# A change to a kernel

A Trainium2 kernel in Tile. Each change is traced through the code before it is run; then its result is given, and at the end why.

## The inputs

From the reference program:

~~~python
D_MODEL = 1024
BATCH = 1
SEQ = 512
DEPTH = 2
HG_HEADS = 4
HG_DIM = 64
HG_WIDTH = HG_HEADS * HG_DIM
HG_CHUNK = 64
ATT_HEADS = 4
ATT_DIM = 64
ATT_WIDTH = ATT_HEADS * ATT_DIM
IDX_HEADS = 8
IDX_DIM = 64
TOPK_MAX = 256
Q_BLOCK = 128
ROPE_THETA = 10000.0
SSM_HEADS = 8
SSM_HEADDIM = 64
SSM_WIDTH = SSM_HEADS * SSM_HEADDIM
SSM_GROUPS = 2
SSM_STATE = 128
SSM_CONV = 4
SSM_CHUNK = 128
CONV_CH = SSM_WIDTH + 2 * SSM_GROUPS * SSM_STATE
MIX_WIDTH = HG_WIDTH + ATT_WIDTH + SSM_WIDTH
IN_SPLITS = (HG_WIDTH, HG_WIDTH, HG_WIDTH, HG_WIDTH,
             ATT_WIDTH, ATT_DIM, ATT_DIM, IDX_HEADS * IDX_DIM, IDX_DIM, IDX_HEADS,
             SSM_WIDTH, CONV_CH, SSM_HEADS)
IN_WIDTH = (4 * HG_WIDTH + ATT_WIDTH + 2 * ATT_DIM + IDX_HEADS * IDX_DIM + IDX_DIM + IDX_HEADS
            + SSM_WIDTH + CONV_CH + SSM_HEADS)
D_FF = 2816
EPS = 1e-6
NEG_BIG = -1e30
kernel_name = "hybrid_hgrn2_dsa_ssd_macaron_adaln"
_drawn_inputs = setup_inputs
def setup_inputs(seed: int = 0) -> dict:
    key = jax.random.key(seed)
    ks = jax.random.split(key, 24)
    f32 = jnp.float32
    def nrm(k, shape, s):
        return jax.random.normal(k, shape, f32) * s
    x = nrm(ks[0], (BATCH, SEQ, D_MODEL), 1.0)
    c = nrm(ks[1], (BATCH, D_MODEL), 1.0)
    w_ada = nrm(ks[2], (DEPTH, D_MODEL, 9 * D_MODEL), 0.5 * D_MODEL ** -0.5)
    b_ada = nrm(ks[3], (DEPTH, 9 * D_MODEL), 0.02)
    norm_g = 1.0 + nrm(ks[4], (DEPTH, 3, D_MODEL), 0.05)
    w_ffn_gu = nrm(ks[5], (DEPTH, 2, D_MODEL, 2 * D_FF), D_MODEL ** -0.5)
    w_ffn_down = nrm(ks[6], (DEPTH, 2, D_FF, D_MODEL), D_FF ** -0.5)
    w_in = nrm(ks[7], (DEPTH, D_MODEL, IN_WIDTH), D_MODEL ** -0.5)
    w_out = nrm(ks[8], (DEPTH, MIX_WIDTH, D_MODEL), MIX_WIDTH ** -0.5)
    lb_logits = nrm(ks[9], (DEPTH, HG_WIDTH), 1.0)
    hg_norm_g = 1.0 + nrm(ks[10], (DEPTH, HG_WIDTH), 0.05)
    idx_k_norm_g = 1.0 + nrm(ks[11], (DEPTH, IDX_DIM), 0.05)
    idx_k_norm_b = nrm(ks[12], (DEPTH, IDX_DIM), 0.01)
    conv_w = nrm(ks[13], (DEPTH, SSM_CONV, CONV_CH), SSM_CONV ** -0.5)
    conv_b = nrm(ks[14], (DEPTH, CONV_CH), 0.01)
    dt0 = jnp.exp(jax.random.uniform(ks[15], (DEPTH, SSM_HEADS), f32, math.log(1e-3), math.log(1e-1)))
    dt_bias = dt0 + jnp.log(-jnp.expm1(-dt0))
    a_log = jnp.log(jax.random.uniform(ks[16], (DEPTH, SSM_HEADS), f32, 1.0, 16.0))
    d_skip = 1.0 + nrm(ks[17], (DEPTH, SSM_HEADS), 0.1)
    ssm_norm_g = 1.0 + nrm(ks[18], (DEPTH, SSM_WIDTH), 0.05)
    final_norm_g = 1.0 + nrm(ks[19], (D_MODEL,), 0.05)
    return {"x": x, "c": c, "w_ada": w_ada, "b_ada": b_ada, "norm_g": norm_g,
            "w_ffn_gu": w_ffn_gu, "w_ffn_down": w_ffn_down, "w_in": w_in, "w_out": w_out,
            "lb_logits": lb_logits, "hg_norm_g": hg_norm_g, "idx_k_norm_g": idx_k_norm_g,
            "idx_k_norm_b": idx_k_norm_b, "conv_w": conv_w, "conv_b": conv_b, "dt_bias": dt_bias,
            "a_log": a_log, "d_skip": d_skip, "ssm_norm_g": ssm_norm_g, "final_norm_g": final_norm_g}
def setup_inputs(seed=0):
    import zlib
    import numpy as np
    out = dict(_drawn_inputs(seed))
    spreads = {}
    factors = {'hg_norm_g': 7.421,
     'idx_k_norm_g': 8.0,
     'idx_k_norm_b': 8.0,
     'conv_b': 8.0,
     'd_skip': 3.173,
     'ssm_norm_g': 3.647}
    for name, (base, spread) in spreads.items():
        noise = np.random.default_rng([zlib.crc32(name.encode()), seed]).standard_normal(out[name].shape)
        drawn = base * np.exp(spread * noise) if base else spread * noise
        out[name] = __import__('jax').numpy.asarray(drawn.astype(out[name].dtype))
    for name, factor in factors.items():
        out[name] = (out[name] * factor).astype(out[name].dtype)
    return out
~~~

## The kernel

This version passes the check below. Parts that the changes do not touch are left out, as marked.

~~~python
import math
from contextlib import ExitStack
import numpy as np
import concourse.bacc as bacc
import concourse.bass as bass
import concourse.tile as tile
from concourse import mybir
from concourse.bass_utils import run_bass_kernel_spmd
F32 = mybir.dt.float32
F32R = mybir.dt.float32r
U8 = mybir.dt.uint8
AF = mybir.ActivationFunctionType
OP = mybir.AluOpType
AX = mybir.AxisListType
P = 128
D = 1024
S = 512
NF = D // P
NB = S // P
DEPTH = 2
DFF = 2816
NJ = DFF // P
EPS = 1e-6
NEG = -1e30
GONE = -3e38
TOPK = 128
IH = 8
AH = 4
SH = 8
WAHEAD = 3000
ZD, ZH, ZF = (0.0, 0.7), (0.0, 0.9), (0.0, 1.0)
SLOTS = {"H": 16, "A": 14, "B": 16, "C": 16}
WBUF = 3
NU = 18
DSPLIT = ((0, 6), (6, 11))
LEVELS = (64, 32, 16, 8, 4, 2, 1)
C_PERM, C_UP, C_LOW, C_NEG, C_COSF, C_SINF, C_COST, C_SINT, C_OH, C_END = (
    0, 128, 256, 384, 512, 1024, 1536, 1664, 1792, 1856)
V_BADA, V_NG, V_HGG, V_SSG, V_CW, V_CB, V_DS, V_END = 0, 72, 96, 98, 102, 134, 142, 146
R_KG, R_KB, R_DTB, R_ALOG, R_END = 0, 64, 128, 136, 144
def body(nc, tc, A):
    ctx = ExitStack()
    with ctx:
        pool = lambda name, bufs, **kw: ctx.enter_context(tc.tile_pool(name=name, bufs=bufs, **kw))
        cp = pool("consts", 1)
        wp = pool("weights", 4)
        ap = pool("acts", 1)
        sp = pool("small", 2)
        pm = pool("psmm", 3, space=bass.MemoryType.PSUM)
        pq = pool("pssm", 2, space=bass.MemoryType.PSUM)
        V, ACT, PE, GP = nc.vector, nc.scalar, nc.tensor, nc.gpsimd
        def act(tag, name, dt=F32, shape=(P, S)):
            return ap.tile(list(shape), dt, name=name, tag="act" + tag, bufs=SLOTS[tag])
        def mm(name, shape=(P, S)):
            return pm.tile(list(shape), F32, name=name, tag="mm")
        def sm(name, shape=(P, S)):
            return pq.tile(list(shape), F32, name=name, tag="sm", bufs=3)
        def hm(name, shape=(P, S)):
            return pq.tile(list(shape), F32, name=name, tag="hm", bufs=2)
        def blk(b):
            return slice(b * P, (b + 1) * P)
        with tc.high_priority(WAHEAD):
            ident = cp.tile([P, P], F32, name="ident")
            nc.sync.dma_start(ident, A["ident"])
            cT = cp.tile([P, NF], F32, name="cT")
            nc.sync.dma_start(cT, A["cT"])
            vec = [cp.tile([P, V_END], F32, name=f"vec{l}") for l in range(DEPTH)]
            nc.sync.dma_start(vec[0], A["vecs"][0])
            X = []
            for f in range(NF):
                t = cp.tile([P, S], F32, name=f"x{f}")
                nc.sync.dma_start(t, A["xT"][:, f, :])
                X.append(t)
        cst = cp.tile([P, C_END], F32, name="cst")
        perm = cst[:, C_PERM:C_PERM + P]
# ... lines 76 to 82 left out
        fng = cp.tile([P, NF], F32, name="fng")
        masks = cp.tile([P, len(LEVELS), NB * 64], U8, name="masks")
        lbl = cp.tile([P, DEPTH, 2], F32, name="lbl")
        rows = [cp.tile([P, R_END], F32, name=f"rows{l}") for l in range(DEPTH)]
        onehot = cp.tile([P, 8, 8], F32R, name="onehot")
        def late_constants():
            nc.sync.dma_start(cst, A["cst"])
            nc.sync.dma_start(vec[1], A["vecs"][1])
            nc.sync.dma_start(fng, A["fng"])
            nc.sync.dma_start(lbl, A["lbl"])
            for l in range(DEPTH):
                nc.sync.dma_start(rows[l], A["rows"][l])
            V.tensor_copy(onehot, cst[:, C_OH:C_OH + 64].rearrange("p (r c) -> p r c", r=8))
        ones = cp.tile([P, P], F32, name="ones")
        V.memset(ones, 1.0)
        mhalf = cp.tile([P, 16], F32, name="mhalf")
        V.memset(mhalf, -0.5)
        cond = cp.tile([P, NF], F32, name="cond")
        with tc.high_priority(WAHEAD):
            ACT.activation(cond, cT, AF.Silu)
        lbs = cp.tile([P, DEPTH, 2, 2], F32, name="lbs")
        def lower_bounds():
            w = cp.tile([P, 4, 2], F32, name="lbw")
            e0, e1, t0 = w[:, 0], w[:, 1], w[:, 2]
            V.tensor_tensor(t0, lbl[:, 0], lbl[:, 1], op=OP.max)
            V.tensor_tensor(e0, lbl[:, 0], t0, op=OP.subtract)
            V.tensor_tensor(e1, lbl[:, 1], t0, op=OP.subtract)
            ACT.activation(w[:, 0:2], w[:, 0:2], AF.Exp)
            V.tensor_add(t0, e0, e1)
            V.reciprocal(t0, t0)
            V.tensor_mul(e0, e0, t0)
            V.tensor_mul(e1, e1, t0)
            V.tensor_sub(lbs[:, 0, 0], e0, e0)
            V.tensor_add(t0, e0, e1)
            V.tensor_sub(lbs[:, 1, 0], t0, e0)
            for l in range(DEPTH):
                V.tensor_scalar(lbs[:, l, 1], lbs[:, l, 0], -1.0, 1.0, op0=OP.mult, op1=OP.add)
        mod = [cp.tile([P, NU, 4], F32, name=f"mod{l}") for l in range(DEPTH)]
        gsc = [cp.tile([P, 3, NF], F32, name=f"gsc{l}") for l in range(DEPTH)]
        gate_of = lambda l, i, f: mod[l][:, i * 6 + 4 + f // 4, f % 4:f % 4 + 1]
        shift_of = lambda l, i, f: mod[l][:, i * 6 + f // 2, 2 * (f % 2) + 1:2 * (f % 2) + 2]
        pending = []
        def ada_acc(l, u, first=False):
            acc = act("C", "adaacc")
            for k in range(NF):
                raw = act("C", "adaw")
                nc.sync.dma_start(raw, A["wada"][l, u, k])
                if k == 0:
                    V.tensor_scalar(acc, raw, cond[:, 0:1], None, op0=OP.mult)
                else:
                    V.scalar_tensor_tensor(acc, raw, cond[:, k:k + 1], acc, op0=OP.mult, op1=OP.add)
            if first:
                ps = sm("adaps", (P, 4))
                for c in range(4):
                    PE.matmul(ps[:, c:c + 1], acc[:, blk(c)], ones[:, 0:1], start=True, stop=True)
                ada_fin(l, u, ps)
                return
            hi, lo = act("C", "adahi", F32R), act("C", "adalo", F32R)
            ACT.activation(hi, acc, AF.Copy)
            V.tensor_sub(lo, acc, hi.bitcast(F32))
            pending.append((l, u, hi, lo))
        def ada_fin(l, u, ps):
            V.tensor_add(mod[l][:, u], ps, vec[l][:, V_BADA + 4 * u:V_BADA + 4 * u + 4])
            i, r = divmod(u, 6)
            if r < 4:
                o = V_NG + i * NF + 2 * r
                V.scalar_tensor_tensor(gsc[l][:, i, 2 * r:2 * r + 2], mod[l][:, u, 0:4:2], 1.0,
                                       vec[l][:, o:o + 2], op0=OP.add, op1=OP.mult)
            elif i != 1:
                V.tensor_scalar(mod[l][:, u], mod[l][:, u], 0.5, None, op0=OP.mult)
        def ada_flush():
            n = len(pending)
            if not n:
                return
            ps = sm("adaps")
            for r, (l, u, hi, lo) in enumerate(pending):
                PE.matmul(ps[:8], onehot[:, r], hi, start=r == 0, stop=False)
                PE.matmul(ps[:8], onehot[:, r], lo, start=False, stop=r == n - 1)
            row = act("C", "adarow")
            ACT.activation(row[:8], ps[:8], AF.Copy)
            pt = sm("adapt", (P, 4, 8))
            for c in range(4):
                PE.transpose(pt[:, c], row[:8, blk(c)], ident[:8, :8])
            for r, (l, u, hi, lo) in enumerate(pending):
                ada_fin(l, u, pt[:, :, r])
            pending.clear()
        def ada_side(items):
            for it in items:
                if it is None:
                    ada_flush()
                elif it == 0:
                    yield
                else:
                    if len(pending) >= 3:
                        ada_flush()
                    ada_acc(*it)
                    yield
        HS = S // 2
        half = lambda th: slice(th * HS, (th + 1) * HS)
        ssq_t = {}
        def sumsq(f, cols=slice(0, S)):
            if f == 0:
                ssq_t["t"] = act("C", "ssq")
                ACT.activation(ssq_t["t"], X[f], AF.Square)
                return
            if cols.start == 0:
                ssq_t["sq"] = act("C", "sq")
            sq = ssq_t["sq"][:, cols]
            ACT.activation(sq, X[f][:, cols], AF.Square)
            o = ssq_t["t"][:, cols]
            (GP if f < NF - 1 else V).tensor_add(o, o, sq)
        def rstd_rows(th, rb=None):
            ps = sm("msps", (P, 2))
            for b in range(2):
                PE.matmul(ps[:, b:b + 1], ssq_t["t"][:, blk(2 * th + b)], ones[:, 0:1], start=True, stop=True)
            rs = sp.tile([P, 2], F32, name="rs")
            V.tensor_scalar(rs, ps, 1.0 / D, EPS, op0=OP.mult, op1=OP.add)
            GP.tensor_tensor(rs, rs, mhalf[:, :2], op=OP.pow)
            if rb is None:
                rb = sm("rsb", (P, HS))
            for b in range(2):
                PE.transpose(rb[:, blk(b)], rs[:, b:b + 1].to_broadcast([P, P]), ident)
            return rb
        def norm(l, i):
            start = l == 0 and i == 0
            hh = [act("H", "hhi", F32R) for f in range(NF)]
            hl = [act("H", "hlo", F32R) for f in range(NF)]
            ada_flush()
            def scale(f, cols, rb):
                t = act("C", "ht", shape=(P, rb.shape[-1]))
                V.scalar_tensor_tensor(t, X[f][:, cols], gsc[l][:, i, f:f + 1], rb, op0=OP.mult, op1=OP.mult)
                sh = shift_of(l, i, f)
                hi, lo = hh[f][:, cols], hl[f][:, cols]
                ACT.activation(hi, t, AF.Identity, bias=sh)
                V.scalar_tensor_tensor(lo, t, sh, hi.bitcast(F32), op0=OP.add, op1=OP.subtract)
            if start:
                rb = sm("rsb")
                for th in range(2):
                    rstd_rows(th, rb[:, half(th)])
                for f in range(NF):
                    if f % 2 == 0 and f:
                        with tc.high_priority(WAHEAD):
                            ada_acc(0, f // 2, True)
                    scale(f, slice(0, S), rb)
                return hh, hl
            for th in range(2):
                rb = rstd_rows(th)
                for f in range(NF):
                    scale(f, half(th), rb)
            return hh, hl
        def weights(src, n):
            with tc.high_priority(WAHEAD):
                raw = wp.tile([P, n], F32, name="wraw", tag="wraw")
                nc.sync.dma_start(raw, src)
                hi = wp.tile([P, n], F32R, name="whi", tag="whi", bufs=WBUF)
                lo = wp.tile([P, n], F32R, name="wlo", tag="wlo", bufs=WBUF)
                ACT.activation(hi, raw, AF.Copy)
                V.tensor_sub(lo, raw, hi.bitcast(F32))
            return hi, lo
        def mm3(ps, wh, wl, xh, xl, first, last):
            PE.matmul(ps, wh, xh, start=first, stop=False)
            PE.matmul(ps, wh, xl, start=False, stop=False)
            PE.matmul(ps, wl, xh, start=False, stop=last)
        def ffn(l, w, side):
            i = 2 * w
            n = NJ // 2
            full = slice(0, S)
            start = l == 0 and i == 0
            gu = {}
            if start:
                gu[0] = [weights(A["wgu"][l, w, 0, g], 1024) for g in range(2)]
            hh, hl = norm(l, i)
            if start:
                late_constants()
            for hf in range(2):
                ah, al = [], []
                for jj in range(n):
                    j = hf * n + jj
                    wg, wu = gu.get(j) or [weights(A["wgu"][l, w, j, g], 1024) for g in range(2)]
                    pg, pu = mm("pg"), sm("pu")
                    if start and j == 0:
                        sched = [(k, full, x) for k in range(NF) for x in ((wg, pg), (wu, pu))]
                    elif j == 0:
                        sched = [(k, c, x) for c in (half(0), half(1)) for k in range(NF) for x in ((wg, pg), (wu, pu))]
                    else:
                        sched = [(k, full, x) for x in ((wg, pg), (wu, pu)) for k in range(NF)]
                    for k, c, ((wh, wl), ps) in sched:
                        mm3(ps[:, c], wh[:, blk(k)], wl[:, blk(k)], hh[k][:, c], hl[k][:, c], k == 0, k == NF - 1)
                    a = act("C", "a")
                    ACT.activation(a, pg, AF.Silu)
                    V.tensor_mul(a, a, pu)
                    hi, lo = act("A", "ahi", F32R), act("B", "alo", F32R)
                    ACT.activation(hi, a, AF.Copy)
                    V.tensor_sub(lo, a, hi.bitcast(F32))
                    ah.append(hi)
                    al.append(lo)
                    next(side, None)
                for f in range(NF):
                    pd = mm("pd")
                    ws = [weights(A["wdn"][l, w, hf, f, :, j0 * P:j1 * P], (j1 - j0) * P) for j0, j1 in DSPLIT]
                    tail = hf == 1 and f == NF - 1
                    for c in ((half(0), half(1)) if tail else (full,)):
                        for (wh, wl), (j0, j1) in zip(ws, DSPLIT):
                            for j in range(j0, j1):
                                mm3(pd[:, c], wh[:, blk(j - j0)], wl[:, blk(j - j0)], ah[j][:, c], al[j][:, c],
                                    j == 0, j == n - 1)
                        V.scalar_tensor_tensor(X[f][:, c], pd[:, c], gate_of(l, i, f), X[f][:, c],
                                               op0=OP.mult, op1=OP.add)
                        if hf == 1:
                            sumsq(f, c)
                    next(side, None)
            for _ in side:
                pass
        def bc(t, n, m):
            return t[:, :, None].to_broadcast([P, n, m])
        def mixer(l):
            hh, hl = norm(l, 1)
            vc, rw = vec[l], rows[l]
            def fm(c):
                wh, wl = weights(A["winF"][l, c], 1024)
                ps = mm("pf")
                for k in range(NF):
                    mm3(ps, wh[:, blk(k)], wl[:, blk(k)], hh[k], hl[k], k == 0, k == NF - 1)
                return ps
            def tm_group(name, n, kc, first=False):
                pp = [mm("pt", (P, 2, n)) for _ in range(2)]
                ps = [pp[b // 2][:, b % 2] for b in range(NB)]
                ws = [weights(A[name][l, q], kc * n) for q in range(NF // kc)]
                for bs in (((0, 1), (2, 3)) if first else (range(NB),)):
                    for kk in range(NF):
                        wh, wl = ws[kk // kc]
                        k = kk % kc
                        wk = slice(k * n, (k + 1) * n)
                        for b in bs:
                            o = ps[b]
                            first = kk == 0 and b % 2 == 0
                            last = kk == NF - 1 and b % 2 == 1
                            g = dict(skip_group_check=True)
                            PE.matmul(o, hh[kk][:, blk(b)], wh[:, wk], start=first, stop=False, **g)
                            PE.matmul(o, hl[kk][:, blk(b)], wh[:, wk], start=False, stop=False, **g)
                            PE.matmul(o, hh[kk][:, blk(b)], wl[:, wk], start=False, stop=last, **g)
                return ps
            def rope_fm(ps):
                raw = act("A", "rraw")
                ACT.activation(raw, ps, AF.Copy)
                pr = sm("rrot")
                PE.matmul(pr, perm, raw, start=True, stop=True)
                o = act("A", "rope")
                V.tensor_tensor(o, pr, sinF, op=OP.mult)
                GP.tensor_tensor(raw, raw, cosF, op=OP.mult)
                V.tensor_add(o, o, raw)
                return o
            kx = act("A", "kx", shape=(P, 2, NB, 64))
            av = sp.tile([P, NB, 64], F32, name="av", bufs=1)
            iw = sp.tile([P, NB, IH], F32, name="iw", bufs=1)
            dtr = sp.tile([P, NB, SH], F32, name="dtr", bufs=1)
            pB = tm_group("winB", 208, 4, True)
            for b in range(NB):
                V.tensor_copy(kx[:, 0, b], pB[b][:, 0:64])
                ACT.activation(av[:, b], pB[b][:, 64:128], AF.Copy)
                V.tensor_copy(kx[:, 1, b], pB[b][:, 128:192])
                V.tensor_scalar(iw[:, b], pB[b][:, 192:200], IH ** -0.5 * 64 ** -0.5, None, op0=OP.mult)
                V.tensor_copy(dtr[:, b], pB[b][:, 200:208])
            ik = kx[:, 1]
            mean = sp.tile([P, NB], F32, name="lnm")
            V.tensor_reduce(mean, ik, axis=AX.X, op=OP.add)
            V.tensor_scalar(mean, mean, 1.0 / 64, None, op0=OP.mult)
            V.tensor_tensor(ik, ik, bc(mean, NB, 64), op=OP.subtract)
            lsq = sp.tile([P, NB, 64], F32, name="lsq", bufs=1)
            ACT.activation(lsq, ik, AF.Square)
            var = sp.tile([P, NB], F32, name="lnv")
            V.tensor_reduce(var, lsq, axis=AX.X, op=OP.add)
            V.tensor_scalar(var, var, 1.0 / 64, EPS, op0=OP.mult, op1=OP.add)
            GP.tensor_tensor(var, var, mhalf[:, :NB], op=OP.pow)
            V.tensor_tensor(ik, ik, bc(var, NB, 64), op=OP.mult)
            V.tensor_tensor(ik, ik, rw[:, None, R_KG:R_KG + 64].to_broadcast([P, NB, 64]), op=OP.mult)
            V.tensor_tensor(ik, ik, rw[:, None, R_KB:R_KB + 64].to_broadcast([P, NB, 64]), op=OP.add)
            t1 = sp.tile([P, NB, 32], F32, name="rt1")
            kT = []
            for w in (1, 0):
                kr = act("A", "kr", shape=(P, NB, 2, 64))
                x1, x2 = kx[:, w, :, 0:32], kx[:, w, :, 32:64]
                o1, o2 = kr[:, :, 0, 0:32], kr[:, :, 0, 32:64]
# ... lines 366 to 381 left out
            def topk():
# ... lines 383 to 399 left out
                for j in range(1, NB):
                    n = (j + 1) * P
                    acc = selb[j]
                    m8 = sp.tile([P, 8], F32, name="m8")
# ... lines 404 to 440 left out
            def hgrn():
# ... lines 442 to 521 left out
                hss = sp.tile([P, NB, 4], F32, name="hss")
                for i in range(2):
                    Yhg[i] = act("B", "yhg", shape=(P, 2, 256))
                for b in range(NB):
# ... lines 526 to 535 left out
                    if b < NB - 1:
                        for f in range(2):
                            pk = hm("hps", (P, P))
                            PE.matmul(pk, kd[f][:, b], vb[:, blk(f)], start=True, stop=True)
                            sn = sp.tile([P, P], F32, name="hst", bufs=4)
# ... lines 541 to 552 left out
                    sq = sp.tile([P, 4, 64], F32, name="hsq")
# ... lines 554 to 562 left out
            def zipped(*gens):
                todo = [[t0, (t1 - t0) / n, g] for g, n, t0, t1 in gens]
                while todo:
                    e = min(todo, key=lambda e: e[0])
                    e[0] += e[1]
                    if next(e[2], e) is e:
                        todo.remove(e)
            Yatt = [act("A", "yatt", shape=(P, 2, 256)) for _ in range(2)]
            def attend(j):
                n = (j + 1) * P
                po = sm("apo", (P, AH, 64))
                rsum = sp.tile([P, AH], F32, name="rsum")
                for h in range(AH):
# ... lines 576 to 579 left out
                    mx = sp.tile([P, 1], F32, name="amx", bufs=4)
# ... lines 581 to 596 left out
            def attends():
                for j in range(NB):
                    attend(j)
                    yield
            def dsa():
                yield from topk()
                yield from attends()
            zipped((dsa(), 17, *ZD), (hgrn(), 12, *ZH), (fill(), 12, *ZF))
            Yss = []
            def ssd():
                NH = NB * SH
                fl = lambda t: t.rearrange("p b h -> p (b h)")
                dt = sp.tile([P, NB, SH], F32, name="dt", bufs=1)
                V.tensor_tensor(dtr, dtr, rw[:, None, R_DTB:R_DTB + SH].to_broadcast([P, NB, SH]), op=OP.add)
                u1 = sp.tile([P, NB, SH], F32, name="spu", bufs=1)
                u2 = sp.tile([P, NB, SH], F32, name="spv", bufs=1)
                u3 = sp.tile([P, NB, SH], F32, name="spw", bufs=1)
# ... lines 614 to 626 left out
                am = sp.tile([P, SH], F32, name="am")
                ACT.activation(am, rw[:, R_ALOG:R_ALOG + SH], AF.Exp)
                da = sp.tile([P, NB, SH], F32, name="da", bufs=1)
# ... lines 630 to 634 left out
                acs = sp.tile([P, NB, SH], F32, name="acs", bufs=1)
                dec = sp.tile([P, 3, NB, SH], F32, name="dec", bufs=1)
# ... lines 637 to 642 left out
                sss = sp.tile([P, NB, 2], F32, name="sss")
                for b in range(NB):
# ... lines 645 to 653 left out
                    cbm = sp.tile([P, 2, P], F32, name="cbm")
# ... lines 655 to 669 left out
                    for f in range(4):
                        PE.matmul(py[:, blk(f)], xbc[f][:, blk(b)], dsd[:, f], start=True, stop=False,
                                  skip_group_check=True)
                        for h in (2 * f, 2 * f + 1):
                            PE.matmul(py[:, h * 64:(h + 1) * 64], mts[h // 4][:, h % 4], xdt[:, h], start=False,
                                      stop=True, skip_group_check=True)
                    if b:
                        yb = act("H", "yss")
                        pf = mm("pyo")
                        for g in range(2):
                            PE.matmul(pf[:, g * 256:(g + 1) * 256], xbc[6 + g][:, blk(b)],
                                      prev[:, g * 4:g * 4 + 4], start=True, stop=True)
                        y3 = yb.rearrange("p (h v) -> p h v", h=SH)
                        V.tensor_tensor(y3, pf.rearrange("p (h v) -> p h v", h=SH), bc(dec[:, 0, b], SH, 64), op=OP.mult)
                        V.tensor_add(yb, yb, py)
                        V.tensor_mul(sz[b], sz[b], yb)
                        yb = sz[b]
                    else:
                        yb = sz[b]
                        V.tensor_mul(yb, py, sz[b])
                    Yss.append(yb)
                    for g in range(2):
                        sq = sp.tile([P, 256], F32, name="ssq", bufs=1)
                        ACT.activation(sq, yb[:, g * 256:(g + 1) * 256], AF.Square, accum_out=sss[:, b, g:g + 1])
                    if b < NB - 1:
                        GP.tensor_tensor(xdt, xdt, bc(dec[:, 1, b], SH, 64), op=OP.mult)
                        pbt = mm("pbt", (P, 2, P))
                        for g in range(2):
                            PE.transpose(pbt[:, g], xbc[4 + g][:, blk(b)], ident)
                        bt = sp.tile([P, 2, P], F32, name="bt")
                        ACT.activation(bt, pbt, AF.Copy)
                        pst = mm("pst", (P, SH, 64))
                        for g in range(2):
                            PE.matmul(pst[:, g * 4:g * 4 + 4], bt[:, g], xdt[:, g * 4:g * 4 + 4], start=True, stop=True)
                        nx = act("H", "prev", shape=(P, SH, 64))
                        if b == 0:
                            ACT.activation(nx, pst, AF.Copy)
                        else:
                            GP.tensor_tensor(nx, prev, bc(dec[:, 2, b], SH, 64), op=OP.mult)
                            V.tensor_add(nx, nx, pst)
                        prev = nx
                ss2 = sss.rearrange("p b g -> p (b g)")
                V.tensor_scalar(ss2, ss2, 1.0 / 256, EPS, op0=OP.mult, op1=OP.add)
                GP.tensor_tensor(ss2, ss2, mhalf[:, :2 * NB], op=OP.pow)
                for b in range(NB):
                    for g in range(2):
# ... lines 716 to 720 left out
            def ycols(f, b):
                if f >= 4:
                    return Yss[b][:, blk(f - 4)]
                return (Yhg if f < 2 else Yatt)[b // 2][:, b % 2, blk(f % 2)]
            yh, yl = {}, {}
            def ysplit(f, tag):
                ps = hm("pyt")
                for b in range(NB):
                    PE.transpose(ps[:, blk(b)], ycols(f, b), ident)
                hi, lo = act(tag, "yhi", F32R), act(tag, "ylo", F32R)
                if f in (2, 3):
                    ACT.activation(hi, ps, AF.Copy)
                    V.tensor_sub(lo, ps, hi.bitcast(F32))
                else:
                    c = V_HGG + f if f < 2 else V_SSG + f - 4
                    sc = vc[:, c:c + 1]
                    ACT.activation(hi, ps, AF.Copy, scale=sc)
                    V.scalar_tensor_tensor(lo, ps, sc, hi.bitcast(F32), op0=OP.mult, op1=OP.subtract)
                yh[f], yl[f] = hi, lo
            def project(last):
                order = (4, 5, 6, 7) if last else (0, 1, 2, 3)
                for f in range(NF):
                    if f % 2 == 0:
                        wh, wl = weights(A["wout"][l, last, f // 2], 1024)
                    ps = mm("po") if last else hm("po")
                    for c in ((half(0), half(1)) if last and f == NF - 1 else (slice(0, S),)):
                        for i, k in enumerate(order):
                            w = blk(f % 2 * 4 + i)
                            mm3(ps[:, c], wh[:, w], wl[:, w], yh[k][:, c], yl[k][:, c], i == 0, i == 3)
                        V.scalar_tensor_tensor(X[f][:, c], ps[:, c], gate_of(l, 1, f), X[f][:, c],
                                               op0=OP.mult, op1=OP.add)
                        if last:
                            sumsq(f, c)
            for f in (0, 1, 2, 3):
                ysplit(f, "B")
            project(0)
            for f in (4, 5, 6, 7):
                ysplit(f, "H")
            project(1)
        with tc.high_priority(WAHEAD):
            for f in range(NF):
                sumsq(f)
            ada_acc(0, 0, True)
        U = lambda l, *r: [(l, u) for u in r]
        spread = lambda us: [v for u in us for v in (0, u)]
        sides = {
            (0, 0): spread(U(0, 4, 5)) + [None] + spread(U(0, *range(6, 18))),
            (0, 1): spread(U(1, *range(18))),
        }
        for l in range(DEPTH):
            ffn(l, 0, ada_side(sides.get((l, 0), [])))
            if l == 0:
                with tc.high_priority(WAHEAD):
                    for h in range(2):
                        mraw = wp.tile([P, 4, NB * 64], F32, name="mraw", tag="wraw")
                        n = min(4, len(LEVELS) - 4 * h)
                        nc.sync.dma_start(mraw[:, :n], A["masks"][:, 4 * h:4 * h + n])
                        V.tensor_copy(masks[:, 4 * h:4 * h + n], mraw[:, :n])
                lower_bounds()
            mixer(l)
            ffn(l, 1, ada_side(sides.get((l, 1), [])))
        for th in range(2):
            rb = rstd_rows(th)
            for f in range(NF):
                t = act("C", "fin", shape=(P, HS))
                V.scalar_tensor_tensor(t, X[f][:, half(th)], fng[:, f:f + 1], rb, op0=OP.mult, op1=OP.mult)
                nc.sync.dma_start(A["out"][:, f, half(th)], t)
def constants():
    i = np.arange(P)
# ... lines 790 to 804 left out
    for li, m in enumerate(LEVELS):
        t = i.reshape(-1, 2, m)[:, 1].reshape(-1)[None, :]
        s = i[:, None]
        masks[:, li] = np.tile((s // (2 * m) == t // (2 * m)) & (s % (2 * m) < m), (1, NB))
    return cst, masks
def lay_out(x, c, w_ada, b_ada, norm_g, w_ffn_gu, w_ffn_down, w_in, w_out, lb_logits, hg_norm_g,
            idx_k_norm_g, idx_k_norm_b, conv_w, conv_b, dt_bias, a_log, d_skip, ssm_norm_g, final_norm_g):
    C = np.ascontiguousarray
    fm = lambda v: v.reshape(-1, P).T
    I = {}
    I["xT"] = C(x[0].T.reshape(NF, P, S).transpose(1, 0, 2))
    I["cT"] = C(fm(c[0]))
    cols = []
    for i in range(3):
        for f in range(NF):
            cols += [(3 * i + 1) * NF + f, 3 * i * NF + f]
        cols += [(3 * i + 2) * NF + f for f in range(NF)]
    wa = w_ada.reshape(DEPTH, NF, P, 72, P)[:, :, :, cols].reshape(DEPTH, NF, P, NU, S)
    I["wada"] = C(wa.transpose(0, 3, 1, 2, 4))
    ba = b_ada.reshape(DEPTH, 72, P)[:, cols].transpose(0, 2, 1)
    vecs, rows = [], []
    for l in range(DEPTH):
        vecs.append(np.concatenate(
            [ba[l], fm(norm_g[l].reshape(-1)), fm(hg_norm_g[l]), fm(ssm_norm_g[l]),
             fm(conv_w[l].reshape(-1)), fm(conv_b[l]), fm(np.repeat(d_skip[l], 64))], axis=1))
        rows.append(np.broadcast_to(np.concatenate([idx_k_norm_g[l], idx_k_norm_b[l], dt_bias[l], a_log[l]]),
                                    (P, R_END)))
    I["vecs"] = C(np.stack(vecs))
    I["rows"] = C(np.stack(rows))
    I["lbl"] = C(lb_logits.reshape(DEPTH, 2, P).transpose(2, 0, 1))
    I["fng"] = C(fm(final_norm_g))
    I["wgu"] = C(w_ffn_gu.reshape(DEPTH, 2, NF, P, 2, NJ, P).transpose(0, 1, 5, 4, 3, 2, 6)
                 .reshape(DEPTH, 2, NJ, 2, P, 1024))
    I["wdn"] = C(w_ffn_down.reshape(DEPTH, 2, 2, NJ // 2, P, NF, P).transpose(0, 1, 2, 5, 4, 3, 6)
                 .reshape(DEPTH, 2, 2, NF, P, NJ // 2 * P))
    hq, hf, hi, hg, aq, ak, av, iq, ik, iw, sz, sxbc, sdt = np.split(
        w_in, [256, 512, 768, 1024, 1280, 1344, 1408, 1920, 1984, 1992, 2504, 3528], axis=2)
    F = np.concatenate([aq, iq, hf, hq, sxbc], axis=2)
    I["winF"] = C(F.reshape(DEPTH, NF, P, 18, P).transpose(0, 3, 2, 1, 4).reshape(DEPTH, 18, P, 1024))
    def tm(parts, kc):
        w = np.concatenate(parts, axis=2)
        n = w.shape[2]
        return C(w.reshape(DEPTH, NF // kc, kc, P, n).transpose(0, 1, 3, 2, 4).reshape(DEPTH, NF // kc, P, kc * n))
    I["winV"] = tm([hi], 4)
    I["winB"] = tm([ak, av, ik, iw, sdt], 4)
    I["winG"] = tm([hg], 4)
    I["winC0"] = tm([sz[:, :, :256]], 4)
    I["winC1"] = tm([sz[:, :, 256:]], 4)
    I["wout"] = C(w_out.reshape(DEPTH, 2, 4, P, 4, 2, P).transpose(0, 1, 4, 3, 5, 2, 6).reshape(DEPTH, 2, 4, P, 1024))
    I["cst"], I["masks"] = constants()
    I["ident"] = np.eye(P, dtype=np.float32)
    return I
def build(I):
    nc = bacc.Bacc("TRN2", target_bir_lowering=False, num_devices=1)
    A = {k: nc.dram_tensor(k, v.shape, mybir.dt.from_np(v.dtype), kind="ExternalInput").ap() for k, v in I.items()}
    A["out"] = nc.dram_tensor("out", (P, NF, S), F32, kind="ExternalOutput").ap()
    with tile.TileContext(nc) as tc:
        body(nc, tc, A)
    if not nc.is_finalized():
        nc.finalize()
    return nc
def kernel(**inputs):
    I = lay_out(**{k: np.asarray(v) for k, v in inputs.items()})
    nc = build(I)
    r = run_bass_kernel_spmd(nc, [I], core_ids=[0])
    out = r.results[0]["out"]
    return np.ascontiguousarray(out.transpose(1, 0, 2).reshape(D, S).T)[None]
~~~

## The check

Each version is built for the chip and then run in the instruction-level simulator with its race detector on. The run must end, and the outputs must be finite and agree with the reference within bounds. A version can fail by a data race, a semaphore race, a deadlock, NaN or inf, wrong values, a read of memory that it has not written, or a refusal by the build. The simulator fills memory that was never written with NaN and refuses most reads of bytes that still belong to an earlier tile. Tile gives a tile its slot at its first write; tiles of one tag take their slots in the order in which the code first writes them, while other ready work may be reordered; a deadlock over slots is found when the kernel is built.

## Change 1, to the kernel above

~~~diff
--- before.py
+++ after.py
@@ -28,6 +28,8 @@
 AH = 4
 SH = 8
 WAHEAD = 3000
+NS = 3
+KD = 4
 ZD, ZH, ZF = (0.0, 0.7), (0.0, 0.9), (0.0, 1.0)
 SLOTS = {"H": 16, "A": 14, "B": 16, "C": 16}
 WBUF = 3
@@ -59,7 +61,7 @@
             return pq.tile(list(shape), F32, name=name, tag="hm", bufs=2)
         def blk(b):
             return slice(b * P, (b + 1) * P)
-        with tc.high_priority(WAHEAD):
+        with tc.high_priority(0):
             ident = cp.tile([P, P], F32, name="ident")
             nc.sync.dma_start(ident, A["ident"])
             cT = cp.tile([P, NF], F32, name="cT")
@@ -98,7 +100,7 @@
         mhalf = cp.tile([P, 16], F32, name="mhalf")
         V.memset(mhalf, -0.5)
         cond = cp.tile([P, NF], F32, name="cond")
-        with tc.high_priority(WAHEAD):
+        with tc.high_priority(0):
             ACT.activation(cond, cT, AF.Silu)
         lbs = cp.tile([P, DEPTH, 2, 2], F32, name="lbs")
         def lower_bounds():
@@ -122,7 +124,27 @@
         gate_of = lambda l, i, f: mod[l][:, i * 6 + 4 + f // 4, f % 4:f % 4 + 1]
         shift_of = lambda l, i, f: mod[l][:, i * 6 + f // 2, 2 * (f % 2) + 1:2 * (f % 2) + 2]
         pending = []
-        def ada_acc(l, u, first=False):
+        def ada_first(u):
+            acc = act("B", "adaacc")
+            ps = hm("adaps", (P, 4))
+            g = dict(skip_group_check=True)
+            def rows_sum(t, w, first, last):
+                for c in range(4):
+                    PE.matmul(ps[:, c:c + 1], t[:, blk(c)], w, start=first and c == 0, stop=last and c == 3, **g)
+            raws = []
+            for k in range(NF):
+                raws.append(act("C", "adaw"))
+                nc.sync.dma_start(raws[k], A["wada"][0, u, k])
+            for k, raw in enumerate(raws):
+                if k == 0:
+                    V.tensor_scalar(acc, raw, cond[:, 0:1], None, op0=OP.mult)
+                elif k < KD:
+                    V.scalar_tensor_tensor(acc, raw, cond[:, k:k + 1], acc, op0=OP.mult, op1=OP.add)
+                else:
+                    rows_sum(raw, cond[:, k:k + 1], k == KD, False)
+            rows_sum(acc, ones[:, 0:1], False, True)
+            ada_fin(0, u, ps)
+        def ada_acc(l, u):
             acc = act("C", "adaacc")
             for k in range(NF):
                 raw = act("C", "adaw")
@@ -131,12 +153,6 @@
                     V.tensor_scalar(acc, raw, cond[:, 0:1], None, op0=OP.mult)
                 else:
                     V.scalar_tensor_tensor(acc, raw, cond[:, k:k + 1], acc, op0=OP.mult, op1=OP.add)
-            if first:
-                ps = sm("adaps", (P, 4))
-                for c in range(4):
-                    PE.matmul(ps[:, c:c + 1], acc[:, blk(c)], ones[:, 0:1], start=True, stop=True)
-                ada_fin(l, u, ps)
-                return
             hi, lo = act("C", "adahi", F32R), act("C", "adalo", F32R)
             ACT.activation(hi, acc, AF.Copy)
             V.tensor_sub(lo, acc, hi.bitcast(F32))
@@ -180,19 +196,19 @@
         HS = S // 2
         half = lambda th: slice(th * HS, (th + 1) * HS)
         ssq_t = {}
-        def sumsq(f, cols=slice(0, S)):
+        def sumsq(f, cols=slice(0, S), eng=GP):
             if f == 0:
-                ssq_t["t"] = act("C", "ssq")
+                ssq_t["t"] = act("A" if eng is V else "C", "ssq")
                 ACT.activation(ssq_t["t"], X[f], AF.Square)
                 return
             if cols.start == 0:
-                ssq_t["sq"] = act("C", "sq")
+                ssq_t["sq"] = act("A" if eng is V else "C", "sq")
             sq = ssq_t["sq"][:, cols]
             ACT.activation(sq, X[f][:, cols], AF.Square)
             o = ssq_t["t"][:, cols]
-            (GP if f < NF - 1 else V).tensor_add(o, o, sq)
+            (eng if f < NF - 1 else V).tensor_add(o, o, sq)
         def rstd_rows(th, rb=None):
-            ps = sm("msps", (P, 2))
+            ps = (sm if rb is None else hm)("msps", (P, 2))
             for b in range(2):
                 PE.matmul(ps[:, b:b + 1], ssq_t["t"][:, blk(2 * th + b)], ones[:, 0:1], start=True, stop=True)
             rs = sp.tile([P, 2], F32, name="rs")
@@ -204,34 +220,25 @@
                 PE.transpose(rb[:, blk(b)], rs[:, b:b + 1].to_broadcast([P, P]), ident)
             return rb
         def norm(l, i):
-            start = l == 0 and i == 0
             hh = [act("H", "hhi", F32R) for f in range(NF)]
             hl = [act("H", "hlo", F32R) for f in range(NF)]
             ada_flush()
             def scale(f, cols, rb):
-                t = act("C", "ht", shape=(P, rb.shape[-1]))
+                t = act("C" if rb.shape[-1] == HS else "B", "ht", shape=(P, rb.shape[-1]))
                 V.scalar_tensor_tensor(t, X[f][:, cols], gsc[l][:, i, f:f + 1], rb, op0=OP.mult, op1=OP.mult)
                 sh = shift_of(l, i, f)
                 hi, lo = hh[f][:, cols], hl[f][:, cols]
                 ACT.activation(hi, t, AF.Identity, bias=sh)
                 V.scalar_tensor_tensor(lo, t, sh, hi.bitcast(F32), op0=OP.add, op1=OP.subtract)
-            if start:
-                rb = sm("rsb")
-                for th in range(2):
-                    rstd_rows(th, rb[:, half(th)])
-                for f in range(NF):
-                    if f % 2 == 0 and f:
-                        with tc.high_priority(WAHEAD):
-                            ada_acc(0, f // 2, True)
-                    scale(f, slice(0, S), rb)
-                return hh, hl
+            if l == 0 and i == 0:
+                return hh, hl, scale
             for th in range(2):
                 rb = rstd_rows(th)
                 for f in range(NF):
                     scale(f, half(th), rb)
             return hh, hl
         def weights(src, n):
-            with tc.high_priority(WAHEAD):
+            with tc.high_priority(max(0, min(WAHEAD, tc.cur_priority - floor[0]))):
                 raw = wp.tile([P, n], F32, name="wraw", tag="wraw")
                 nc.sync.dma_start(raw, src)
                 hi = wp.tile([P, n], F32R, name="whi", tag="whi", bufs=WBUF)
@@ -243,31 +250,67 @@
             PE.matmul(ps, wh, xh, start=first, stop=False)
             PE.matmul(ps, wh, xl, start=False, stop=False)
             PE.matmul(ps, wl, xh, start=False, stop=last)
+        floor = [0]
+        def begin(pre):
+            with tc.high_priority(0):
+                for f in range(NF):
+                    sumsq(f, eng=V)
+                hh, hl, scale = norm(0, 0)
+                rb = hm("rsb")
+                for th in range(2):
+                    rstd_rows(th, rb[:, half(th)])
+                W = []
+                for u in range(4):
+                    ada_first(u)
+                    for f in (2 * u, 2 * u + 1):
+                        scale(f, slice(0, S), rb)
+                    for j in range(NS):
+                        if u == 0:
+                            pre[j] = mm("pg"), sm("pu")
+                            W.append([first_weights(A["wgu"][0, 0, j, g]) for g in range(2)])
+                        for (wh, wl), ps in zip(W[j], pre[j]):
+                            for k in (2 * u, 2 * u + 1):
+                                b = blk(k % 4)
+                                mm3(ps, wh[k // 4][:, b], wl[k // 4][:, b], hh[k], hl[k], k == 0, k == NF - 1)
+            floor[0] = tc.cur_priority
+            return hh, hl
+        def first_weights(src):
+            raw = wp.tile([P, 1024], F32, name="wraw", tag="wraw")
+            nc.sync.dma_start(raw, src)
+            hi, lo = [], []
+            for q in range(2):
+                c = slice(q * 512, (q + 1) * 512)
+                h, t = act("A", "fwh", F32R), act("B", "fwl", F32R)
+                ACT.activation(h, raw[:, c], AF.Copy)
+                V.tensor_sub(t, raw[:, c], h.bitcast(F32))
+                hi.append(h)
+                lo.append(t)
+            return hi, lo
         def ffn(l, w, side):
             i = 2 * w
             n = NJ // 2
             full = slice(0, S)
-            start = l == 0 and i == 0
-            gu = {}
-            if start:
-                gu[0] = [weights(A["wgu"][l, w, 0, g], 1024) for g in range(2)]
-            hh, hl = norm(l, i)
-            if start:
-                late_constants()
+            pre = {}
+            if l == 0 and i == 0:
+                hh, hl = begin(pre)
+            else:
+                hh, hl = norm(l, i)
             for hf in range(2):
                 ah, al = [], []
                 for jj in range(n):
                     j = hf * n + jj
-                    wg, wu = gu.get(j) or [weights(A["wgu"][l, w, j, g], 1024) for g in range(2)]
-                    pg, pu = mm("pg"), sm("pu")
-                    if start and j == 0:
-                        sched = [(k, full, x) for k in range(NF) for x in ((wg, pg), (wu, pu))]
-                    elif j == 0:
-                        sched = [(k, c, x) for c in (half(0), half(1)) for k in range(NF) for x in ((wg, pg), (wu, pu))]
+                    if j in pre:
+                        pg, pu = pre[j]
                     else:
-                        sched = [(k, full, x) for x in ((wg, pg), (wu, pu)) for k in range(NF)]
-                    for k, c, ((wh, wl), ps) in sched:
-                        mm3(ps[:, c], wh[:, blk(k)], wl[:, blk(k)], hh[k][:, c], hl[k][:, c], k == 0, k == NF - 1)
+                        pg, pu = mm("pg"), sm("pu")
+                        wg, wu = [weights(A["wgu"][l, w, j, g], 1024) for g in range(2)]
+                        if j == 0:
+                            sched = [(k, c, x) for c in (half(0), half(1)) for k in range(NF)
+                                     for x in ((wg, pg), (wu, pu))]
+                        else:
+                            sched = [(k, full, x) for x in ((wg, pg), (wu, pu)) for k in range(NF)]
+                        for k, c, ((wh, wl), ps) in sched:
+                            mm3(ps[:, c], wh[:, blk(k)], wl[:, blk(k)], hh[k][:, c], hl[k][:, c], k == 0, k == NF - 1)
                     a = act("C", "a")
                     ACT.activation(a, pg, AF.Silu)
                     V.tensor_mul(a, a, pu)
@@ -277,6 +320,8 @@
                     ah.append(hi)
                     al.append(lo)
                     next(side, None)
+                if l == 0 and i == 0 and hf == 0:
+                    late_constants()
                 for f in range(NF):
                     pd = mm("pd")
                     ws = [weights(A["wdn"][l, w, hf, f, :, j0 * P:j1 * P], (j1 - j0) * P) for j0, j1 in DSPLIT]
@@ -757,10 +802,6 @@
             for f in (4, 5, 6, 7):
                 ysplit(f, "H")
             project(1)
-        with tc.high_priority(WAHEAD):
-            for f in range(NF):
-                sumsq(f)
-            ada_acc(0, 0, True)
         U = lambda l, *r: [(l, u) for u in r]
         spread = lambda us: [v for u in us for v in (0, u)]
         sides = {
~~~

### Trace

1. The hunks, in order.
- `NS = 3`, `KD = 4`: two new constants.
- The initial loads and `cond` go from `high_priority(WAHEAD)` to `high_priority(0)`. Buffers are unchanged.
- New `ada_first(u)`: `acc` in tag actB, `ps` in tag hm, eight `adaw` tiles in actC, grouped fp32 matmuls into four columns of one bank.
- `ada_acc` loses `first` and its `sm("adaps", (P, 4))` branch.
- `sumsq` gains `eng`: with V its tiles go to actA. `rstd_rows` takes `msps` from hm when `rb` is given.
- `norm` puts full-width `ht` in actB and returns `scale` for layer 0, i 0.
- `weights` computes its priority from `tc.cur_priority - floor[0]`.
- New `begin(pre)` and `first_weights`: three pg and three pu banks, 12 `fwh` in actA, 12 `fwl` in actB, six `wraw`.
- `ffn` uses `begin` and `pre`. `late_constants()` moves from after `norm` to after the jj loop of hf 0.
- The opening `sumsq` loop and `ada_acc(0, 0, True)` before the layer loop are removed.

2. Names. `floor` is assigned before any `ffn` call, so the closure in `weights` finds it. `GP` exists when the default `eng=GP` is evaluated. The remaining callers are `sumsq(f, c)`, with `c` positional as `cols`, and `ada_acc(*it)` with two values. The three-value return of `norm(0, 0)` is unpacked only in `begin`. `begin` is called only when `l == 0 and i == 0`; other calls unpack two. Names close.

3. Does the bank use of hm deadlock? First writes: `msps` for th 0, then `rsb`, then `msps` for th 1, then `adaps` for u 0 to 3. `rsb` stays live until `scale(7, ...)`, which needs `gsc` from `ada_first(3)`. The other hm slot then serves each short tile in turn: `msps` frees when `rs` is computed, and each `adaps` frees at `ada_fin`. Slots come from a free pool, so `rsb` need not be recycled in turn. Two slots suffice.

4. PSUM total: mm 3, sm 3, hm 2, which is eight banks. `begin` holds three `pg` and three `pu` at once, exactly the mm and sm slots. Inside `begin` nothing else asks for mm or sm: `norm` calls `ada_flush()`, but `pending` is empty and it returns; `msps` and `adaps` are in hm. At jj 3 the new `pg` waits for the Silu of jj 0, which depends on nothing later. This closes.

5. The actA slots, 14: `ssq` plus seven transient `sq`, then 12 `fwh`. `ssq` is released after the `msps` matmuls, and each `sq` after its add. After that 12 of 14 are held. The first `ahi` follows the last matmul of j 0, which frees four `fwh`. The eleven `ahi` then fit as j 1 and j 2 free eight more. For actB, 16 slots: 12 `fwl`, one `adaacc`, and short `ht` tiles, also enough. For actC, eight `adaw` per u with 16 slots: u 2 waits on u 0's readers only. `wraw` has four slots and six users, each freed by its own ACT copy and V subtraction, neither of which needs a later `wraw`.

6. The flags in `rows_sum`. At k = 4, c = 0 has `start=True`, so the bank's bits are cleared and column 0 is overwritten. At k = 4, c = 1, 2, 3 have `start=False`: their bits are clear, so they overwrite and set. At k = 5, 6, 7 and for `acc` with `ones[:, 0:1]` the bits are set, so they add. The Trainium skill's PSUM page states this rule: a matmul without the first flag overwrites where the bit is clear and adds where it is set. The sum is rows 0 to 3 through `acc`, and 4 to 7 direct, so all eight k are counted once. Operands are fp32 in SBUF with a PSUM output of [128, 1]; legal.

7. The first GEMMs. `first_weights` fills `hi[q]` with columns q*512 to (q+1)*512 of the 1024. For k = 0 the lhsT is `wh[0][:, blk(0)]`; for k = 5 it is `wh[1][:, blk(1)]`, original columns 640 to 767, which is block 5. For k = 7 `wh[1][:, blk(3)]` with stop. `hh[k]` is written by `scale(2u)` and `scale(2u+1)` just before use. Indices agree. `shift_of(0, 0, f)` reads `mod[0][:, f // 2]`, and `gsc` is written for 2u and 2u+1 by `ada_fin(0, u, ps)`. Both exist in time.

8. The moved `late_constants()`. It writes `cst`, `vec[1]`, `fng`, `lbl`, `rows` and, through `V.tensor_copy(onehot, cst[...])`, `onehot`. Who reads any of these before the new place? `vec[0]` is loaded in the opening block, so `ada_fin` at layer 0 is served. `ones` and `ident` are written outside it. The reader of `onehot` is `ada_flush`: `PE.matmul(ps[:8], onehot[:, r], hi, ...)`. So the question is whether a non-empty flush occurs in the jj loop of hf 0.

9. The side generator by hand. `sides[(0, 0)]` starts `0, (0, 4), 0, (0, 5), None, 0, (0, 6), 0, (0, 7), ...`. Each jj ends with `next(side, None)`.
- jj 0: item 0, yield.
- jj 1: item (0, 4), `ada_acc` appends to `pending`, yield.
- jj 2: item 0, yield.
- jj 3: item (0, 5), `pending` has two, yield.
- jj 4: item `None`, `ada_flush()` with n = 2, then item 0, yield.
So the flush is emitted at jj 4 of 11, during hf 0.

10. The new call `if l == 0 and i == 0 and hf == 0: late_constants()` stands at the level of the jj loop, after it ends at jj 10. The flush of jj 4 therefore emits matmuls reading `onehot[:, 0]` and `onehot[:, 1]` while no instruction in program order has written `onehot`. The tile's only printed writer is in `late_constants`. Dependencies follow program order, so the later copy becomes a write after the read, not a source for it. Before the change, `late_constants()` followed `norm` and preceded jj 0, so the same flush was served. A second flush also falls in hf 0: (0,6), (0,7) and (0,8) arrive at jj 5, 7 and 9, and the pending-three test fires later, after the move point.

11. Could an omitted line write `onehot`? The left-out lines after `perm` sit before its allocation `onehot = cp.tile(...)`, so they cannot write it. No other printed line does.

12. Remaining places. `rows`, `lbl`, `fng` and the rest of `cst` are first read after hf 0, in `lower_bounds`, the mixer or the final norm. They are served.

13. Weighing. The slots, banks and accumulation flags hold in the printed code. The single fault found is the flush at jj 4, which holds on every schedule: its stationary operand has never been written, and `onehot` has no address before its first write. The forecast is a read of unwritten memory, met at the build's tracing or in the simulator; NaN in `mod[0]` for units 4 and 5 would be the later sign of the same fault.

Verdict before the run: it reads memory that it has not written, or goes out of bounds (chance of passing: 3 in 100).

### Result

The version read memory that it had not written, or went out of bounds.

~~~text
RuntimeError: Attempt to read data for sbuf tensor onehot_102 (id: 24) accessed memory that's uninitialized
~~~

## Trying a fix

Step 10 already names this fault: the message's `onehot_102` (id 24) is the `onehot` tile that the flush at jj 4 reads. A repair must put `late_constants()` before that flush in program order; jj 2, the last preloaded block, still keeps its loads after `begin`.

~~~diff
--- before.py
+++ after.py
@@ -320,7 +320,7 @@
                     ah.append(hi)
                     al.append(lo)
+                    if l == 0 and i == 0 and j == NS - 1:
+                        late_constants()
                     next(side, None)
-                if l == 0 and i == 0 and hf == 0:
-                    late_constants()
                 for f in range(NF):
                     pd = mm("pd")
~~~

The copy into `onehot` now precedes both flushes that read it, so each waits for it. `late_constants()` runs once, since `j` equals 2 only in hf 0, and its targets are single constant tiles, so no slot total changes. The failing run had already been built. What remains is a hidden fault later in the run, or wrong values from the new summation order in `ada_first`; both look unlikely. Chance of passing: 90 in 100.

The patched version passed the check.

The run confirms that the moved call cures the fault: the check passes (not run on a chip). It gives up part of the postponement, from after jj 10 to jj 2. "A repair must put `late_constants()` before that flush" is too strong: the `cst` load and the `onehot` copy would suffice. "Both flushes that read it" is false: by the printed items, eleven non-empty flushes read `onehot`, all after the copy.

## Why change 1 failed

Tile takes dependencies in the order of the code, so a copy written after a read cannot supply it; the two runs bear this out. Before the change the call right after `norm` protected the flush. A chip would be harmed too (not run): the PE would multiply by whatever SBUF held, and the gates of the first FFN in `mod[0]` would be wrong unless those bytes happened to be the right ones.

The trace in hindsight. The forecast was right, for the right cause. Steps 9 and 10 decided it: the items, the two pending units and the next flush, at the first down-projection trip after the call, all hold when recounted.

Step 13 is false in "`onehot` has no address before its first write": the message names an sbuf tensor with an id whose memory was accessed, so the build had placed it. Of the two places that step allows for the read, it was the simulator.

The failing run left steps 3 to 7 untested beyond the build and the run up to that read. The patched version carries the same code through the whole check and passes, which agrees with their verdicts. No step rested on left-out lines: step 11 excluded lines 76 to 82 by position, and the others stand in `mixer` or in `constants()`, so none of them writes `onehot` before the flush. No second fault showed.

To carry over. When a change moves writes later in the code, such as a block of constant loads, list every tile they write and step any interleaved generator by hand to find the first reader in code order. A flush triggered from a side generator can read a constant well before the loop it shares has ended.
